# A change to a kernel

A Trainium2 kernel in raw Bass. Each change is traced through the code before it is run; then its result is given, and at the end why.

## The inputs

From the reference program:

~~~python
D_MODEL = 1024
BATCH = 1
SEQ = 512
DEPTH = 1
HEAD_DIM = 64
N_HEADS_SB = 8
N_HEADS_FOX = 8
D_SB = N_HEADS_SB * HEAD_DIM
D_FOX = N_HEADS_FOX * HEAD_DIM
D_MIX = D_SB + D_FOX
D_IN = 3 * D_SB + 3 * D_FOX + N_HEADS_FOX
D_FF = 2816
D_PLE = 256
BLOCK_Q = 128
EPS = 1e-6
FFN_RES_WEIGHT = 0.5
FORGET_BIAS_INIT = 3.0
kernel_name = "hybrid_stickbreak_fox_macaron_block"
_drawn_inputs = setup_inputs
def setup_inputs(seed: int = 0) -> dict:
    key = jax.random.key(seed)
    ks = iter(jax.random.split(key, 32))
    def dense(shape, fan_in):
        return jax.random.normal(next(ks), (DEPTH,) + shape, jnp.float32) * (fan_in ** -0.5)
    def gain(dim):
        return 1.0 + 0.02 * jax.random.normal(next(ks), (DEPTH, dim), jnp.float32)
    inp = {}
    inp["x"] = jax.random.normal(next(ks), (BATCH, SEQ, D_MODEL), jnp.float32)
    inp["p"] = jax.random.normal(next(ks), (DEPTH, BATCH, SEQ, D_PLE), jnp.float32)
    inp["ffn1_pre_g"] = gain(D_MODEL)
    inp["ffn1_w_gate"] = dense((D_MODEL, D_FF), D_MODEL)
    inp["ffn1_w_up"] = dense((D_MODEL, D_FF), D_MODEL)
    inp["ffn1_w_down"] = dense((D_FF, D_MODEL), D_FF)
    inp["ffn1_post_g"] = gain(D_MODEL)
    inp["mix_pre_g"] = gain(D_MODEL)
    inp["w_in"] = dense((D_MODEL, D_IN), D_MODEL)
    inp["b_forget"] = FORGET_BIAS_INIT + 0.5 * jax.random.normal(next(ks), (DEPTH, N_HEADS_FOX), jnp.float32)
    inp["sb_group_g"] = gain(D_SB)
    inp["fox_group_g"] = gain(D_FOX)
    inp["w_out"] = dense((D_MIX, D_MODEL), D_MIX)
    inp["mix_post_g"] = gain(D_MODEL)
    inp["ffn2_pre_g"] = gain(D_MODEL)
    inp["ffn2_w_gate"] = dense((D_MODEL, D_FF), D_MODEL)
    inp["ffn2_w_up"] = dense((D_MODEL, D_FF), D_MODEL)
    inp["ffn2_w_down"] = dense((D_FF, D_MODEL), D_FF)
    inp["ffn2_post_g"] = gain(D_MODEL)
    inp["ple_pre_g"] = gain(D_MODEL)
    inp["w_ple_gate"] = dense((D_MODEL, D_MODEL), D_MODEL)
    inp["w_ple_proj"] = dense((D_PLE, D_MODEL), D_PLE)
    inp["ple_post_g"] = gain(D_MODEL)
    return inp
def setup_inputs(seed=0):
    import zlib
    import numpy as np
    out = dict(_drawn_inputs(seed))
    spreads = {}
    factors = {'ffn1_pre_g': 3.938,
     'ffn1_post_g': 5.565,
     'mix_pre_g': 3.333,
     'sb_group_g': 23.919,
     'fox_group_g': 24.442,
     'mix_post_g': 12.32,
     'ffn2_pre_g': 24.019,
     'ffn2_post_g': 37.685,
     'ple_pre_g': 33.9,
     'ple_post_g': 24.111}
    for name, (base, spread) in spreads.items():
        noise = np.random.default_rng([zlib.crc32(name.encode()), seed]).standard_normal(out[name].shape)
        drawn = base * np.exp(spread * noise) if base else spread * noise
        out[name] = __import__('jax').numpy.asarray(drawn.astype(out[name].dtype))
    for name, factor in factors.items():
        out[name] = (out[name] * factor).astype(out[name].dtype)
    return out
~~~

## The kernel

This version passes the check below. Parts that the changes do not touch are left out, as marked.

~~~python
import concourse.bass as bass
from concourse import mybir
from contextlib import ExitStack
P = 128
SEQ = 512
D = 1024
DC = D // P
FF = 2816
FC = FF // P
HEADS = 8
HD = 64
TILES = HEADS // 2
# ... lines 13 to 69 left out
MIX_V = [u for u, unit in enumerate(MIX_FIRST) if unit is None]
# ... lines 71 to 90 left out
X_PIECE = [i for i, (first, end) in enumerate(X_PIECES) for _ in range(first, end)]
# ... lines 92 to 105 left out
def build(nc, t, out):
# ... lines 107 to 111 left out
    with ExitStack() as ctx:
# ... lines 113 to 126 left out
        scratch = sb("scratch", [P, FC * SEQ])
# ... lines 128 to 151 left out
        xs = {j: scratch[:, (14 + 2 * i) * SEQ:(16 + 2 * i) * SEQ].rearrange("p (k n) -> p k n", n=2 * P)
              for i, j in enumerate((K_T1, K_T3, K_T2, K_U2))}
# ... lines 154 to 206 left out
        w_hi, w_lo, w_used = sem("w_hi"), sem("w_lo"), sem("w_used")
# ... lines 208 to 223 left out
        first_v = sem("first_v")
# ... lines 225 to 229 left out
        l_done, neg_max, p_exp, rcp, p_scaled, pt_done, pt_hi, pt_lo = map(sem, (
            "l_done", "neg_max", "p_exp", "rcp", "p_scaled", "pt_done", "pt_hi", "pt_lo"))
# ... lines 232 to 248 left out
        def _(sp):
# ... lines 250 to 260 left out
            def load_fast(f, q, w):
                par = q % 2
                done = BLOCKS * (FAST * f + q - 2)
                for i, (kind, half) in enumerate(((0, 0), (1, 0), (1, 1), (0, 1))):
# ... lines 265 to 276 left out
            def load_up(f):
# ... lines 278 to 297 left out
                else:
                    def first_unit(u, q, s, kind):
                        load_unit(U_UP[1] + u, u % SLOTS, w[kind][:, 2 * q:2 * q + 2, s * 256:s * 256 + 256], 2)
                    for q in range(4):
                        for i, (s, kind) in enumerate(FIRST_THREE):
# ... lines 303 to 353 left out
            for j, unit in enumerate(MIX_FIRST):
# ... lines 355 to 362 left out
                for k, loaded in enumerate((raw_loaded, raw_loaded_2nd)):
# ... lines 364 to 420 left out
            for i, c in enumerate(LAST_COLS):
# ... lines 422 to 472 left out
        def _(act):
# ... lines 474 to 501 left out
            def factor_halves(n, banks):
                for h, c in enumerate(HALVES):
                    factor(n, 0, banks[h], D, h, c)
            def prep(stage, n, gain, used, between=None):
# ... lines 506 to 508 left out
                for i, k in enumerate(ORDER[stage]):
                    for h, c in enumerate(HALVES if i == 0 else (slice(0, SEQ),)):
# ... lines 511 to 621 left out
            def down(f):
# ... lines 623 to 661 left out
                for m in range(4, 8):
                    if m == 7:
                        act.wait_ge(w_used, base + 8)
                        for h, c in enumerate(HALVES):
                            squares(n, 7, bank[3][:, c], c)
                    else:
                        act.wait_ge(y_done, 6 * f + m)
                        squares(n, m, bank[m - 4][:, :])
                ahead(base, 0, 4, 7)
                if f == 1:
                    act.wait_ge(w_lo, UNITS)
                    e_copy(0)
                factor_halves(n, (bank[4], bank[7]))
            def qk_split(tile, kind):
                first = isinstance(tile, int) and tile == 0
                act.wait_ge(hold_ready, (2, 4)[kind] if first else 6 * tile + (3, 1)[kind])
                q, k, cq = ((q_both, k_twice, 0), (qf_both, kf_twice, 3))[kind]
                for hh in range(2):
                    act.activation(q[hh][halves[hh], :], hold[halves[hh], cq, :], ACT.Copy).then_inc(qk_hi, 1)
                    act.activation(k[hh][halves[hh], :], hold[halves[hh], cq + 1, :], ACT.Copy).then_inc(qk_hi, 1)
            def v_split(tile, kind):
                act.wait_ge(v_t, 2 * tile + kind + 1)
                act.activation(v_r[kind][:, :, :, 0, :], v_source(kind), ACT.Copy).then_inc(v_hi, 1)
            def softplus(hd):
                for b in range(3):
                    e = el[:, 512 * b:512 * b + Z_W[b]]
                    act.wait_ge(z_done, 3 * hd + b + 1)
                    act.activation(e, Z[b][:, 0:Z_W[b]], ACT.Abs).then_inc(absz, 1)
                    act.wait_ge(absz, 3 * hd + b + 1)
                    act.activation(e, e, ACT.Exp, scale=-1.0).then_inc(exp_z, 1)
                    act.wait_ge(exp_z, 3 * hd + b + 1)
                    act.activation(e, e, ACT.Ln, bias=1.0).then_inc(lnz, 1)
                for b in range(3):
                    c = slice(512 * b, 512 * b + Z_W[b])
                    act.wait_ge(sp_full, 3 * hd + b + 1)
                    act.activation(sp_r[0][:, c], spf[:, c], ACT.Copy).then_inc(sp_hi, 1)
            def mixer_start():
                ahead(U_MIX, 0, TILE_UNITS, 7)
                factor(N_MIX_PRE, 0, bank[2], D)
                act.sem_inc(a_exp, 1)
                qk_split(0, 0)
                act.wait_ge(f4_ready, 1)
                act.wait_ge(b_loaded, 16)
                act.activation(fa, fz, ACT.Abs, bias=b_col[:, :]).then_inc(f_act, 1)
                act.wait_ge(f_act, 1)
                act.activation(fa, fa, ACT.Exp, scale=-1.0).then_inc(f_act, 1)
                act.wait_ge(f_act, 2)
                act.activation(fa, fa, ACT.Ln, bias=1.0).then_inc(f_act, 1)
                qk_split(0, 1)
                act.wait_ge(f_step, 4)
                act.wait_ge(f4_zero, 1)
                act.activation(f4[0:HEADS, :], fl, ACT.Copy).then_inc(f_act, 1)
                act.wait_ge(f_act, 4)
                act.activation(f4[64:64 + HEADS, :], plain(f4[0:HEADS, :]), ACT.Copy, scale=-1.0).then_inc(f_act, 1)
                act.wait_ge(f_step, 5)
                act.activation(f4[96:96 + HEADS, :], plain(f4[32:32 + HEADS, :]), ACT.Copy, scale=-1.0).then_inc(f_act, 1)
                softplus(0)
                ahead(U_MIX, 0, TILE_UNITS, 8)
                ahead(U_MIX, 0, TILE_UNITS, 9)
            def mixer_tile(j, more):
                for hh in range(2):
                    hd = 2 * j + hh
                    def part_out(x):
                        for r, b in zip(PART_AT[hh][x // 2], PART_BANKS[hh][x // 2]):
                            if r < EVICTED:
                                act.wait_ge(w_used, U_OUT + r + 1)
                                act.activation(xg[:, 0, PART_ROW[r], :], bank[b][:, :], ACT.Copy).then_inc(part_hi, 1)
                            if (hh, x) != (1, 2):
                                ahead(U_OUT, 0, 0, r)
                    def unit(x):
                        if more:
                            ahead(U_TILE, j, TILE_UNITS, 6 * hh + x)
                        elif x % 2 == 0:
                            part_out(x)
                    def softmax_exp(i, b):
                        lb, at, w = L_AT[b]
                        src = L_BANKS[lb % 2][:, at:at + w]
                        first = 512 * lb + at
                        act.wait_ge(neg_max, 4 * hd + (1, 3, 3, 4)[i])
                        act.activation(pr[:, first:first + w], src, ACT.Exp, bias=stat[:, 0, b:b + 1],
                                       accum_out=stat[:, 1, b:b + 1]).then_inc(p_exp, 1)
                    if hh == 0:
                        v_split(j, 0)
                        if not more:
# ... lines 746 to 753 stand in the diff
                    act.wait_ge(tri_done, hd + 1)
                    for b in range(3):
                        c = slice(512 * b, 512 * b + Z_W[b])
# ... lines 757 to 762 stand in the diff
                    if hh == 0 and more:
                        unit(0)
                        unit(1)
                    if hh == 1 and not more:
                        unit(0)
                    unit(2)
                    unit(3)
                    if hh == 1 and more:
                        qk_split(j + 1, 0)
                    def out_copy(kind):
                        act.wait_ge(o_done, 2 * hd + kind + 2)
                        act.activation(o_sum[halves[hh], kind, :], O_BANK[halves[0], :], ACT.Copy).then_inc(o_half, 1)
                    def out_hi(kind, gain):
                        if hh == 0:
                            return
                        act.wait_ge(o_added, 2 * hd + kind + 2)
                        g = gains[:, ds(GAIN_AT[gain] + j, 1)]
                        act.activation(oT[0][:, ds(j + 4 * kind, 1), :], o_sum[:, kind, :].unsqueeze(1), ACT.Copy,
                                       scale=g).then_inc(o_hi, 1)
                        act.wait_ge(added, ADD_AT[N_SB] + 2 * j + kind)
                        act.activation(o_sq, o_sum[:, kind, :], ACT.Square).then_inc(squared, 1)
                    out_copy(0)
                    for b in range(3):
                        c = slice(512 * b, 512 * b + Z_W[b])
                        act.wait_ge(pt_done, 3 * hd + b + 1)
                        act.activation(pt_r[0][:, c], PT_BANKS[b][:, 0:Z_W[b]],
                                       ACT.Copy).then_inc(pt_hi, 1)
                    if hh == 0:
                        softplus(hd + 1)
                        unit(4)
                        unit(5)
                        out_copy(1)
                    else:
                        if more:
                            qk_split(j + 1, 1)
                            unit(4)
                        out_hi(0, "sb_group_g")
                        if not more:
                            for r in PART_AT[1][1] + PART_AT[1][2]:
                                ahead(U_OUT, 0, 0, r)
                        unit(5)
                        out_copy(1)
                        if more:
                            softplus(hd + 1)
                        out_hi(1, "fox_group_g")
            first_w = t["ffn1_w_gate"][0].rearrange("(k p) n -> p k n", p=P)[:, 0:2, 0:256]
            act.dma_start(w_raw[:, 0, :].rearrange("p (k n) -> p k n", k=2), first_w).then_inc(raw_loaded[0], 16)
            act.dma_start(gains[:, :], t["gains"]).then_inc(gains_loaded, 16)
            act.preload_act_table_set("natural_log_exp_and_others")
            def early(base, stride):
                def between(k):
                    if k >= 2:
                        ahead(base, 0, stride, k - 2)
                return between
            def beside_x(k):
                if k == 0:
                    act.wait_ge(wf_zero, 1)
                    act.wait_ge(wf_loaded, 16)
                    act.activation(wf_part[0], wf_raw, ACT.Copy).then_inc(wf_hi, 1)
                else:
                    ahead(U_MIX, 0, TILE_UNITS, k - 1)
            def first_hi(k):
                g = GAIN_AT["ffn1_pre_g"]
                act.wait_ge(x_loaded[X_PIECE[k]], 16)
                if k == 0:
                    act.wait_ge(gains_loaded, 16)
                act.activation(xg[:, 0, k, :], xT[:, k, :], ACT.Copy, scale=gains[:, g + k:g + k + 1]).then_inc(xg_hi, 1)
            def first_square(k):
                squares(N_FFN1_PRE, k, xT[:, k, :])
            split_hi(0, 0)
            first_hi(0)
            first_hi(1)
            split_hi(1, 1)
            first_square(0)
            split_hi(2, 2)
            first_hi(2)
            first_hi(3)
            split_hi(3, 3)
            for k in range(1, 4):
                first_square(k)
# ... lines 843 to 857 left out
            for i in range(DC // 2):
# ... lines 859 to 864 left out
                for a in range(2):
                    m = 2 * i + a
                    for h, c in enumerate(HALVES if m == DC - 1 else (slice(0, SEQ),)):
# ... lines 868 to 896 left out
            for b in range(TB):
# ... lines 898 to 912 left out
                if last:
                    square(2 * b)
                    for i, c in enumerate(LAST_COLS):
# ... lines 916 to 927 left out
        def _(dve):
# ... lines 929 to 948 left out
            def add_last_two(n):
                for h, c in enumerate(HALVES):
# ... lines 951 to 958 left out
            def low(stage, i, gain):
                g = GAIN_AT[gain]
                k = ORDER[stage][i]
                for h, c in enumerate(HALVES if i == 0 else (slice(0, SEQ),)):
# ... lines 963 to 965 left out
            def into_x(stage, n, gain, source, pre_gain, between=None):
# ... lines 967 to 978 left out
                for h, c in enumerate(HALVES):
# ... lines 980 to 1222 left out
                q, k, low, cq = ((q_both, k_twice, k_low, 0), (qf_both, kf_twice, k_aug, 3))[kind]
                for hh in range(2):
                    dve.wait_ge(qk_hi, 8 * tile + (4 * kind + 2 * hh + 1))
                    dve.tensor_tensor(q[hh][others[hh], :], hold[halves[hh], cq, :], plain(q[hh][halves[hh], :]),
                                      SUB).then_inc(qk_lo, 1)
                    dve.wait_ge(qk_hi, 8 * tile + (4 * kind + 2 * hh + 2))
                    dve.tensor_tensor(low[hh][halves[hh], :], hold[halves[hh], cq + 1, :], plain(k[hh][halves[hh], :]),
                                      SUB).then_inc(qk_lo, 1)
            def v_split(tile, kind):
                dve.wait_ge(v_hi, 2 * tile + kind + 1)
                dve.tensor_tensor(v_r[kind][:, :, :, 1, :], v_source(kind), plain(v_r[kind][:, :, :, 0, :]),
                                  SUB).then_inc(v_lo, 1)
            def softplus(hd, b):
                c = slice(512 * b, 512 * b + Z_W[b])
                dve.wait_ge(lnz, 3 * hd + b + 1)
                dve.scalar_tensor_tensor(spf[:, c], Z[b][:, 0:Z_W[b]], 0.0, el[:, c], MAX, ADD).then_inc(sp_full, 1)
            def softplus_lo(hd):
                for b in range(3):
                    c = slice(512 * b, 512 * b + Z_W[b])
                    dve.wait_ge(sp_hi, 3 * hd + b + 1)
                    dve.tensor_tensor(sp_r[1][:, c], spf[:, c], plain(sp_r[0][:, c]), SUB).then_inc(sp_lo, 1)
            def mixer_start():
                ahead(U_MIX, 0, TILE_UNITS, 7)
                dve.memset(scan_ones, 1.0).then_inc(f_step, 1)
                def hold_pair(cp):
                    dve.wait_ge(w_used, U_MIX + MIX_FIRST.index((ORDER[1][-1] // 2, cp)) + 1)
                    for c in MIX_PAIRS[cp]:
                        hold_tile_column(c, bank[MIX_BANK[c]][:, :])
                dve.wait_ge(f_done, 1)
                dve.tensor_copy(fl, bank[3][32:32 + HEADS, :]).then_inc(f_half, 1)
                dve.wait_ge(f_half, 1)
                dve.tensor_tensor(fz, bank[3][0:HEADS, :], fl, ADD).then_inc(f_half, 1)
                dve.wait_ge(f_half, 2)
                dve.wait_ge(rms_ready, SUM_AT[N_MIX_PRE] + 1)
                dve.tensor_tensor(fz, fz, rms[0:HEADS, 0, :], MUL).then_inc(f4_ready, 1)
                hold_pair(1)
                dve.sem_inc(o_added, 1)
                qk_split(0, 0)
                hold_pair(0)
                dve.wait_ge(f4_ready, 1)
                dve.wait_ge(f_act, 3)
                dve.tensor_scalar(fz, fz, b_col[:, :], 0.0, ADD, MIN).then_inc(f_step, 1)
                dve.wait_ge(f_step, 2)
                dve.tensor_tensor(fz, fz, fa, SUB).then_inc(f_step, 1)
                dve.wait_ge(f_step, 3)
                dve.tensor_tensor_scan(fl, scan_ones, fz, 0.0, MUL, ADD).then_inc(f_step, 1)
                dve.wait_ge(f_act, 4)
                dve.wait_ge(f_step, 4)
                dve.tensor_tensor(f4[32:32 + HEADS, :], fl, plain(f4[0:HEADS, :]), SUB).then_inc(f_step, 1)
                qk_split(0, 1)
                dve.wait_ge(w_used, U_MIX + MIX_V[1] + 1)
                hold_tile_column(2, bank[MIX_BANK[2]][:, :], first_v)
                for b in range(3):
                    softplus(0, b)
                softplus_lo(0)
                ahead(U_MIX, 0, TILE_UNITS, 8)
                ahead(U_MIX, 0, TILE_UNITS, 9)
                dve.memset(acc[:, 0, :], 0.0).then_inc(acc_zero, 1)
                dve.memset(acc[:, 1, :], 0.0).then_inc(acc_zero, 1)
            def mixer_tile(j, more):
                for hh in range(2):
                    hd = 2 * j + hh
                    def part_out(x):
                        for r, b in zip(PART_AT[hh][x // 2], PART_BANKS[hh][x // 2]):
                            row = PART_ROW[r]
                            if r < EVICTED:
                                dve.wait_ge(part_hi, r + 1)
                                dve.tensor_tensor(xg[:, 1, row, :], bank[b][:, :], plain(xg[:, 0, row, :]), SUB).then_inc(part_lo, 1)
                            if (hh, x) != (1, 2):
                                ahead(U_OUT, 0, 0, r)
                    def unit(x):
                        if more:
                            ahead(U_TILE, j, TILE_UNITS, 6 * hh + x)
                        elif x % 2 == 0:
                            part_out(x)
                    def project_out(g):
                        if more or (hh, g) == (0, 0):
                            dve.wait_ge(w_used, U_TILE + 6 * hh + 2 * g + 2 + TILE_UNITS * j)
                            hold_tile_column(TILE_COLS[hh][g], G_BANK[:, :])
                    def softmax_max(b):
# ... lines 1303 to 1313 stand in the diff
                        dve.wait_ge(p_exp, 4 * hd + i + 1)
                        dve.reciprocal(stat[:, 2, b:b + 1], stat[:, 1, b:b + 1]).then_inc(rcp, 1)
                        dve.wait_ge(rcp, 4 * hd + i + 1)
                        dve.tensor_scalar(pr[:, c], pr[:, c], stat[:, 2, b:b + 1], None, MUL).then_inc(p_scaled, 1)
                    if hh == 0:
                        v_split(j, 0)
                        if not more:
# ... lines 1321 to 1337 stand in the diff
                    if hh == 0 and more:
                        unit(0)
                        unit(1)
                    if hh == 1 and not more:
                        unit(0)
                    unit(2)
                    project_out(1)
                    unit(3)
                    if hh == 1 and more:
                        qk_split(j + 1, 0)
                    def out_sum(kind):
                        dve.wait_ge(o_half, 2 * hd + kind + 1)
                        dve.tensor_tensor(o_sum[halves[hh], kind, :], O_BANK[halves[1], :], o_sum[halves[hh], kind, :],
                                          ADD).then_inc(o_added, 1)
                    def out_lo(kind, gain):
                        if hh == 0:
                            return
                        dve.wait_ge(o_hi, 2 * j + kind + 1)
                        dve.scalar_tensor_tensor(oT[1][:, ds(j + 4 * kind, 1), :].squeeze(1), o_sum[:, kind, :],
                                                 gains[:, ds(GAIN_AT[gain] + j, 1)],
                                                 plain(oT[0][:, ds(j + 4 * kind, 1), :].squeeze(1)), MUL, SUB).then_inc(o_out, 1)
                        add_out(j, kind)
                    out_sum(0)
                    for b in range(3):
                        c = slice(512 * b, 512 * b + Z_W[b])
                        dve.wait_ge(pt_hi, 3 * hd + b + 1)
                        dve.tensor_tensor(pt_r[1][:, c], PT_BANKS[b][:, 0:Z_W[b]],
                                          plain(pt_r[0][:, c]), SUB).then_inc(pt_lo, 1)
                    if hh == 0:
                        softplus(hd + 1, 0)
                        softplus(hd + 1, 1)
                        project_out(2)
                        softplus(hd + 1, 2)
                        softplus_lo(hd + 1)
                        unit(4)
                        unit(5)
                        out_sum(1)
                    else:
                        if more:
                            qk_split(j + 1, 1)
                            unit(4)
                        project_out(2)
                        out_lo(0, "sb_group_g")
                        if not more:
                            for r in PART_AT[1][1] + PART_AT[1][2]:
                                ahead(U_OUT, 0, 0, r)
                        unit(5)
                        out_sum(1)
                        if more:
                            for b in range(3):
                                softplus(hd + 1, b)
                            softplus_lo(hd + 1)
                        out_lo(1, "fox_group_g")
            def first_lo(k):
                g = GAIN_AT["ffn1_pre_g"]
                dve.wait_ge(xg_hi, k + 1)
                dve.scalar_tensor_tensor(xg[:, 1, k, :], xT[:, k, :], gains[:, g + k:g + k + 1],
                                         plain(xg[:, 0, k, :]), MUL, SUB).then_inc(xg_lo, 1)
            dve.wait_ge(gains_loaded, 16)
            lo_of(1, 0)
            first_lo(0)
            first_lo(1)
            lo_of(2, 1)
            lo_of(3, 2)
            first_lo(2)
            first_lo(3)
            lo_of(4, 3)
            for k in range(1, 4):
                add(N_FFN1_PRE, k)
            for k in range(4, DC):
                first_lo(k)
                ahead(U_UP[0], 0, STEP_UNITS, k - 4)
                add(N_FFN1_PRE, k)
            for j in range(4, EARLY):
                ahead(U_UP[0], 0, STEP_UNITS, j)
            for name in ("ffn1_post_g", "ffn2_post_g"):
                post = gains[:, GAIN_AT[name]:GAIN_AT[name] + DC]
                dve.tensor_scalar(post, post, -0.5, None, MUL).then_inc(gains_halved, 1)
            up(0)
            down(0)
# ... lines 1418 to 1424 left out
            for i in range(DC // 2):
# ... lines 1426 to 1446 left out
                for a in range(2):
# ... lines 1448 to 1452 left out
                    for h, c in enumerate(HALVES if split else (slice(0, SEQ),)):
# ... lines 1454 to 1474 left out
            for b in range(TB):
# ... lines 1476 to 1491 left out
                if last:
                    r = 2 * b + 1
                    for i, c in enumerate(LAST_COLS):
# ... lines 1495 to 1520 left out
        def _(pe):
# ... lines 1522 to 1527 left out
            def first_blocks(stage, dsts, slot, cols):
                k = ORDER[stage][0]
                for h, c in enumerate(HALVES if stage else (slice(0, SEQ),)):
# ... lines 1531 to 1549 left out
            def sum_halves(n, banks):
                pe.wait_ge(added, ADD_AT[n + 1])
                for h, c in enumerate(HALVES):
                    pe.matmul(banks[h][:, c], ones[:, :], acc[:, 0, c], start=True, stop=False, skip_group_check=True)
                if n == N_MIX_POST:
                    pe.wait_ge(squared, SQ_AT[n] + 7)
                    for h, c in enumerate(HALVES):
                        pe.matmul(banks[h][:, c], ones[:, :], sq[:, 0, c], start=False, stop=False, skip_group_check=True)
                for h, c in enumerate(HALVES):
# ... lines 1559 to 1762 left out
                f_gate((2,))
                mix(7, 1)
                sum_rows(N_MIX_PRE, bank[2])
                f_gate((3,)).then_inc(f_done, 1)
                mix(8, 0)
                mix(8, 1)
                for kk in range(4):
                    mix_v(9, kk)
                first_scores(0, 0)
                pe.wait_ge(f4_ready, 1)
            def first_scores(tile, hh):
                pe.wait_ge(k_doubled, 32 * tile + 32)
                pe.wait_ge(qk_lo, 8 * tile + 2 + 2 * hh)
                pe.wait_ge(a_exp, 6 * tile + 3 * hh + 1)
                for b in range(3):
                    for c in Z_BANKS[b]:
                        _, at, w = Z_AT[c]
                        dst = Z[b][:, at:at + w]
                        for k in (k_twice, k_low):
                            pe.matmul(dst, k[hh][:, c * P:(c + 1) * P], q_both[hh][:, c * P:SEQ],
                                      start=at == 0 and k is k_twice, stop=False, skip_group_check=True)
                    masked = P * len(Z_BANKS[b])
                    pe.matmul(Z[b][:, 0:masked], ident_r, mask_sb[:, 0:masked], start=False, stop=True,
                              skip_group_check=True).then_inc(z_done, 1)
            def v_transpose(kind):
                c, b = ((2, T_BANK), (5, O_BANK))[kind]
                for s in range(TB):
                    last = pe.transpose(b[:, s * P:(s + 1) * P], hold[:, c, s * P:(s + 1) * P], ident[:, :])
                last.then_inc(v_t, 1)
            def mixer_tile(j, more):
                for hh in range(2):
                    hd = 2 * j + hh
                    def project(g, halves=(0, 1)):
                        if not more and (hh, g) != (0, 0):
                            return
                        for kh in halves:
                            x = 6 * hh + 2 * g + kh
                            pe.wait_ge(w_lo, U_TILE + x + 1 + TILE_UNITS * j)
                            if kh == 0:
                                pe.wait_ge(hold_ready, 4 + 3 * hh + g + 6 * j)
                            for kk in range(4):
                                k = 4 * kh + kk
                                last = blocks(G_BANK[:, :], (U_TILE + x) % SLOTS, P * kk, xg[:, 0, k, :], xg[:, 1, k, :],
                                              k == 0, k == DC - 1)
                            last.then_inc(w_used, 1)
                    def parts(x):
                        if more:
                            return
                        for r, b in zip(PART_AT[hh][x], PART_BANKS[hh][x]):
                            pe.wait_ge(w_lo, U_OUT + r + 1)
                            if b == 7:
                                pe.wait_ge(v_lo, 2 * TILES - 1)
                            if b == 0:
                                pe.wait_ge(a_exp, 3 * hd + 2)
                            if r == 0:
                                pe.wait_ge(hold_ready, 6 * TILES - 1)
                                pe.wait_ge(o_out, 2 * TILES - 3)
                            if r in BANK4_FREE:
                                pe.wait_ge(part_lo, BANK4_FREE[r])
                            for k in range(TILES - 1):
                                last = blocks(bank[b][:, :], (U_OUT + r) % SLOTS, P * k, oT[0][:, k, :], oT[1][:, k, :],
                                              k == 0, k == TILES - 2)
                            last.then_inc(w_used, 1)
                    def logits(b):
                        lb, at, w = L_AT[b]
                        lbank = L_BANKS[lb % 2]
                        dst = lbank[:, at:at + w]
                        pe.matmul(dst, qf_both[hh][:, b * P:(b + 1) * P], kf_twice[hh][:, 0:w], start=at == 0, stop=False,
                                  skip_group_check=True)
                        last = pe.matmul(dst, q_aug[hh][:, b * P:(b + 1) * P], k_aug[hh][:, 0:w], start=False, stop=False,
                                         skip_group_check=True)
                        if b == 2:
                            return last
                        first = 2 * P if b == 0 else at + b * P
                        return pe.matmul(lbank[:, first:at + (b + 1) * P], ident_r, mask_fx[:, 0:at + (b + 1) * P - first],
                                         start=False, stop=True, skip_group_check=True)
                    def first_logits():
                        pe.wait_ge(first_v, 1)
                        pe.wait_ge(qk_lo, 8 * j + 6 + 2 * hh)
                        pe.wait_ge(fx_doubled[hh], 64 * j + 64)
# ... lines 1843 to 1858 stand in the diff
                        for jc in range(c, TB):
                            jb, jat, jw = Z_AT[jc]
                            off = at + (jc - c) * P
                            lhs = tri_r if jc == c else full_r
                            for part in range(2):
# ... lines 1864 to 1876 stand in the diff
                            b, at, w = Z_AT[c]
                            first = 512 * b + at
                            v = v_cols[kind][:, (2 * c + hh) * P:(2 * c + hh + 1) * P]
                            for part in range(2):
                                last = pe.matmul(O_BANK[:, c * P:SEQ], v, a[part][:, first:first + w], start=c == 0 and part == 0,
                                                 stop=c == TB - 1 and part == 1, skip_group_check=True)
                        last.then_inc(o_done, 1)
                    pe.wait_ge(a_lo, 3 * hd + 3)
                    pe.wait_ge(o_added, 2 * hd + 1)
                    if hh == 0:
                        pe.wait_ge(v_lo, 2 * j + 2)
                    weigh(0, sp_r)
                    pe.wait_ge(p_scaled, 4 * hd + 4)
                    for b in range(3):
                        tbank = PT_BANKS[b]
                        if tbank is T_BANK and not more:
                            pe.wait_ge(part_lo, T_PART[hh])
                        for c in Z_BANKS[b]:
                            _, at, w = Z_AT[c]
                            for q in range(c, TB):
                                lb, lat, _ = L_AT[q]
                                first = 512 * lb + lat + c * P
                                last = pe.transpose(tbank[:, at + (q - c) * P:at + (q - c + 1) * P],
                                                    pr[:, first:first + P], ident[:, :])
                        last.then_inc(pt_done, 1)
                    if hh == 0:
                        first_scores(j, 1)
                    project(2)
                    parts(2)
                    pe.wait_ge(pt_lo, 3 * hd + 3)
                    pe.wait_ge(o_added, 2 * hd + 2)
                    weigh(1, pt_r)
                    if hh == 1 and more:
                        first_scores(j + 1, 0)
            pe.wait_ge(consts, 1)
            keep_busy(14, bank[0])
            pe.wait_ge(consts, IDENT)
            up(0, 0)
            down(0)
            pe.wait_ge(pad_zero, 10)
            mixer_start()
            pe.sem_inc(o_done, 1)
            for j in range(TILES):
                mixer_tile(j, j < TILES - 1)
            def first_halves(i):
                banks = bank[4 * (i % 2):4 * (i % 2) + 4]
                u = pair_unit(i, 0)
                if i == 0:
                    pe.wait_ge(o_out, 2 * TILES - 1)
                if i >= 2:
                    pe.wait_ge(y_out, 2 * i - 2)
                pe.wait_ge(w_lo, u + 1)
                for a in range(2):
                    if i:
                        pe.wait_ge(part_lo, EVICTED)
                        for part in range(2):
                            pe.matmul(banks[a][:, :], ident_r, xg[:, part, 2 * i + a, :], start=part == 0, stop=False,
                                      skip_group_check=True)
                    last = blocks(banks[a][:, :], u % SLOTS, P * a, oT[0][:, TILES - 1, :], oT[1][:, TILES - 1, :],
                                  False, True)
                last.then_inc(w_used, 1)
            def second_halves(i):
                banks = bank[4 * (i % 2):4 * (i % 2) + 4]
                if i == 0:
                    pe.wait_ge(o_out, 2 * TILES)
                if i == 1:
                    pe.wait_ge(ln_done, SUM_AT[N_FOX] + 1)
                if i == DC // 2 - 1:
                    slots = [pair_unit(i, 1 + q) % SLOTS for q in range(2)]
                    for k in range(TILES):
                        q, kk = divmod(k, 2)
                        pe.wait_ge(w_lo, pair_unit(i, 1 + q) + 1)
                        last = blocks(banks[2][:, :], slots[q], 2 * P * kk, oT[0][:, TILES + k, :], oT[1][:, TILES + k, :],
                                      k == 0, k == TILES - 1)
                    last.then_inc(fox_done, 1)
                    pe.wait_ge(y_out, DC - 3)
                    for h, c in enumerate(HALVES):
                        for k in range(TILES):
                            q, kk = divmod(k, 2)
                            last = blocks(LAST_Y[h][:, c], slots[q], 2 * P * kk + P, oT[0][:, TILES + k, c],
# ... lines 1957 to 2048 left out
~~~

## The check

Each version is built for the chip and then run in the instruction-level simulator with its race detector on. The run must end, and the outputs must be finite and agree with the reference within bounds. A version can fail by a data race, a semaphore race, a deadlock, NaN or inf, wrong values, a read of memory that it has not written, or a refusal by the build. The simulator fills memory that was never written with NaN and refuses most reads of bytes that still belong to an earlier tile.

## Change 1, to the kernel above

~~~diff
--- before.py
+++ after.py
@@ -746,8 +746,6 @@
                             ahead(U_TILE, j, TILE_UNITS, 0)
                             ahead(U_TILE, j, TILE_UNITS, 1)
                             unit(0)
-                    for i, b in enumerate((3, 2, 0)):
-                        softmax_exp(i, b)
                     if hh == 1 and more:
                         unit(0)
                         unit(1)
@@ -757,6 +755,8 @@
                         act.activation(el[:, c], Z[b][:, 0:Z_W[b]], ACT.Exp).then_inc(a_exp, 1)
                         act.wait_ge(a_exp, 3 * hd + b + 2)
                         act.activation(sp_r[0][:, c], el[:, c], ACT.Copy).then_inc(a_hi, 1)
+                    for i, b in enumerate((3, 2, 0)):
+                        softmax_exp(i, b)
                     softmax_exp(3, 1)
                     if hh == 0:
                         v_split(j, 1)
@@ -1303,11 +1303,6 @@
                         lb, at, w = L_AT[b]
                         dve.reduce_max(stat[:, 0, b:b + 1], L_BANKS[lb % 2][:, at:at + w], AX, negate=True).then_inc(neg_max, 1)
                     project_out(0)
-                    dve.wait_ge(l_done, 3 * hd + 1)
-                    softmax_max(3)
-                    dve.wait_ge(l_done, 3 * hd + 2)
-                    softmax_max(2)
-                    softmax_max(0)
                     def normalise(i, b):
                         lb, at, w = L_AT[b]
                         c = slice(512 * lb + at, 512 * lb + at + w)
@@ -1321,17 +1316,22 @@
                             ahead(U_TILE, j, TILE_UNITS, 0)
                             ahead(U_TILE, j, TILE_UNITS, 1)
                             unit(0)
-                    for i, b in enumerate((3, 2, 0)):
-                        normalise(i, b)
                     if hh == 1 and more:
                         unit(0)
                         unit(1)
-                    dve.wait_ge(l_done, 3 * hd + 3)
-                    softmax_max(1)
                     for b in range(3):
                         c = slice(512 * b, 512 * b + Z_W[b])
                         dve.wait_ge(a_hi, 3 * hd + b + 1)
                         dve.tensor_tensor(sp_r[1][:, c], el[:, c], plain(sp_r[0][:, c]), SUB).then_inc(a_lo, 1)
+                    dve.wait_ge(l_done, 3 * hd + 1)
+                    softmax_max(3)
+                    dve.wait_ge(l_done, 3 * hd + 2)
+                    softmax_max(2)
+                    softmax_max(0)
+                    for i, b in enumerate((3, 2, 0)):
+                        normalise(i, b)
+                    dve.wait_ge(l_done, 3 * hd + 3)
+                    softmax_max(1)
                     normalise(3, 1)
                     if hh == 0:
                         v_split(j, 1)
@@ -1843,16 +1843,10 @@
                         logits(3).then_inc(l_done, 1)
                         logits(2)
                         logits(0).then_inc(l_done, 1)
-                    if hh == 1 and not more:
-                        first_logits()
                     project(0)
-                    if hh == 1:
-                        parts(0)
-                    if hh == 0 or more:
-                        first_logits()
                     if hh == 0:
                         v_transpose(0)
-                        parts(0)
+                    parts(0)
                     pe.wait_ge(sp_lo, 3 * hd + 3)
                     for c in range(TB):
                         b, at, w = Z_AT[c]
@@ -1864,13 +1858,14 @@
                                 last = pe.matmul(Z[b][:, off:off + jw], lhs, sp_r[part][:, 512 * jb + jat:512 * jb + jat + jw],
                                                  start=False, stop=(jc == TB - 1 and part == 1), skip_group_check=True)
                     last.then_inc(tri_done, 1)
-                    pe.wait_ge(p_exp, 4 * hd + 1)
-                    logits(1).then_inc(l_done, 1)
+                    first_logits()
                     if hh == 0:
                         pe.wait_ge(hold_ready, 6 * j + 5)
                         pe.wait_ge(o_added, 2 * hd + 1)
                         v_transpose(1)
                     project(1)
+                    pe.wait_ge(p_exp, 4 * hd + 1)
+                    logits(1).then_inc(l_done, 1)
                     parts(1)
                     def weigh(kind, a):
                         for c in range(TB):
~~~

### Trace

1. The diff, hunk by hunk.
   - ACT, first and second hunks: `softmax_exp` for b=3,2,0 moves from before the `tri_done` wait to after the `a_exp`/`a_hi` loop. It touches `pr`, `stat`, the L banks, `neg_max` and `p_exp`.
   - DVE, first and second hunks: the `l_done` waits, `softmax_max` and `normalise` for 3,2,0 move behind the `a_lo` loop, and `softmax_max(1)` goes behind them.
   - PE, first hunk: `first_logits()` leaves both places ahead of the triangle matmuls; `v_transpose(0)` and `parts(0)` now follow `project(0)` directly.
   - PE, second hunk: `first_logits()` comes after `tri_done`. `logits(1)` and its `p_exp` wait move behind `v_transpose(1)` and `project(1)`.

2. ACT and DVE order around the softmax. Could the moved waits close a cycle? For hd=0, PE issues triangle, then `first_logits` (`l_done` 1, 2). ACT waits `tri_done` 1, does the three exps and copies, then waits `neg_max` 1. DVE does the `a_lo` loop, waits `l_done` 1, gives `neg_max` 1. ACT gives `p_exp` 1, on which PE waits before `logits(1)`. The third `l_done` then releases `softmax_max(1)`, `neg_max` 4 and `p_exp` 4. The counts 4*hd+(1,3,3,4) keep their order, since the maxima still run 3,2,0,1. No cycle here.

3. `logits(1)` now stands behind `project(1)`. Does `project(1)` need something ACT or DVE makes only after `l_done` 3? At hh=0 with `more`, x=2,3 need `w_lo` up to U_TILE+4. `unit(0)` and `unit(1)` come after `normalise(3, 1)`. The body of `ahead` is left out; the start splits units 0 to 3 and then calls `ahead(..., k - 4)` from 0, which fits a lead of four. With that lead, units 2 and 3 come from `ahead(U_MIX, ..., 8)` and 9, already issued in `mixer_start`. At hh=1, x=8,9 come from units 4 and 5 of hh=0. The printed code shows no cycle.

4. `v_transpose(1)` waits `hold_ready` 6*j+5 and `o_added` 2*hd+1. `project_out(0)` at hh=0 still heads the DVE's tile and supplies the former before any moved wait; `o_added` 1 for tile 0 is the `sem_inc` in `mixer_start`. Both close.

5. The last tile, `parts(0)` before `first_logits`. At hh=0 it waits `hold_ready` 23 and `o_out` 5, both from tile 2 or earlier; a bank 7 part also waits `v_lo` 7, given by `v_split(3, 0)`, which follows `v_transpose(0)`. The DVE reaches that with no logits needed. The bank tables are left out, so an L bank among the parts cannot be tested; the printed special cases name banks 0, 4 and 7.

6. Waits that left with the block. `first_logits` opens with `pe.wait_ge(first_v, 1)`, `qk_lo` and `fx_doubled`. The latter two serve the logits. Who needs `first_v`? It is raised by `hold_tile_column(2, bank[MIX_BANK[2]][:, :], first_v)`, the write of `hold` column 2 for tile 0. `v_transpose(0)` picks `((2, T_BANK), (5, O_BANK))[0]`, so it reads `hold[:, 2, ...]`. Before, at hh=0, `first_logits()` stood ahead of it on PE and carried the wait. Now it stands behind the triangle.

7. Does another wait order that read? On later tiles `project(0)` waits `hold_ready` 4+6*j: for j=1 that is 10, reached by the last of the six columns per tile, so column 2 is covered. For j=0 it is 4. The four come from `hold_pair(1)` and `hold_pair(0)`; `qk_split(0, ...)` accepts 2 and 4 for the two q/k pairs, so these are columns 0, 1, 3, 4. Column 2 raises `first_v` instead.

8. Other PE waits before the read in tile 0: `k_doubled` 32, `qk_lo` 2 (from `qk_split(0, 0)`, ahead of the column 2 write), `a_exp` 1 (an ACT `sem_inc`), `f4_ready` 1 (earlier still), and `w_lo` U_TILE+2 in `project(0)`. With the lead of step 3, U_TILE+2 comes from `ahead(U_MIX, 0, TILE_UNITS, 7)`, the DVE's first statement in `mixer_start`, before the write. `sp_lo` 3, later than the write, is awaited only after `v_transpose(0)`. The engines are independent processors ordered only by semaphores (the Trainium skill, "Trainium Architecture — The Big Picture"). PE's earlier `mix_v` produces the bank that DVE copies; it does not wait for the copy.

9. Consequence: a VectorE write of `hold` column 2 and a TensorE read of it have nothing between them. The DVE must first get through `qk_split(0, 1)`, behind the ACT forget-gate chain, so a stale read is possible too; the race holds whatever the timing.

10. Forecast: the unordered pair in tile 0 exists on every schedule and ranks first; unwritten `hold` data, or wrong values, would follow only if the transpose actually arrives early. No deadlock shows. The race detector should report a data race on `hold`.

Verdict before the run: it fails with a data race (chance of passing: 6 in 100).

### Result

The version failed with a data race.

~~~text
RaceCondition: Single-core race (core 0)
READ(scratch) without proper synchronization with prior op WRITE(scratch) which is DVE instruction #348, but this READ is only synchronized with DVE instructions through #339.
Prior Instruction I-3424 : DVE TensorScalarPtr wait:S[w_used]>=78 out=[dt.float32@scratch_set+1024:[[11264, 128], [1, 512]]] in=[dt.float32@bank7_set:[[512, 128], [1, 512]], 1, dt.float32@rms_set:[[1024, 128], [1, 512]]] op0=AluOpType.mult reverse0=False op1=AluOpType.mult reverse1=False apply_transpose=False is_tensor_scalar_addr=False is_scalar_tensor_tensor=True is_tensor_tensor_scan=False negate_second_output=False  update:S[first_v]++1
Current Instruction I-7269 :  PE Matmult out=[dt.float32@bank7_set:[[512, 128], [1, 128]]] in=[dt.float32@ident_set:[[128, 128], [1, 128]], dt.float32@scratch_set+1024:[[11264, 128], [1, 128]]] start_tensor_calc=True stop_tensor_calc=True is_transpose=True tile_size=(128, 128) tile_position=(0, 0) 
~~~

## Trying a fix

Steps 6 to 9 found this: I-7269 is the tile 0 transpose of `hold` column 2, I-3424 the DVE write that raises `first_v`. bank7 also appears in both instructions. The wait must precede `v_transpose(0)`; the moved softmax work can stay.

~~~diff
--- before.py
+++ after.py
@@ -1846,4 +1846,5 @@
                     project(0)
                     if hh == 0:
+                        pe.wait_ge(first_v, 1)
                         v_transpose(0)
                     parts(0)
~~~

The wait orders the `hold` column 2 write, and the DVE's read of bank 7, before the first transpose. The DVE raises `first_v` in `mixer_start`, before `softplus(0, b)`, so it needs nothing that PE issues after this point, and later tiles pass it at once. The main risk is a second fault hidden by the first: the bank tables and the SP queue are left out, and the last tile's `parts(0)` now precedes `first_logits()`. Chance of passing: 86 in 100.

The patched version passed the check.

The run confirms that the wait before `v_transpose(0)` closes the race and that the simulator found no second fault; the patched version was not run on a chip. It cures the fault and keeps every move of the change. No needed overlap is given up: TensorE awaits `sp_lo` 3, raised after the column 2 write, right afterwards in tile 0. The `first_v` wait inside `first_logits()` is now redundant, but harmless.

## Why change 1 failed

The deciding rule is that only semaphores order the engines (the Trainium skill, "Trainium Architecture — The Big Picture"). Before the change, the wait inside `first_logits()` protected the transpose. Results on a chip can be harmed: the transpose may read stale columns, and its write can also meet the VectorE read of bank 7, a collision by the Trainium skill's PSUM page. How often is not known.

The trace in hindsight. Steps 6 to 9 decided it, and they hold.

Step 5 is false in "both from tile 2 or earlier". `hold_ready` is 4 after the start and gains 6 in each of tiles 0 to 2, so 22; the 23rd comes from `project_out(0)` in the last tile itself. It still precedes the moved waits, so the closure stands. `o_out` 5 is indeed from tile 2.

Steps 3 and 8 rested on an assumed lead of four in the left-out `ahead`. The result settles step 8's part: the `w_lo` wait did not reach the write, TensorE being ordered only through #339. Step 5's bank tables stayed unseen; the patched version passing shows no deadlock in the simulator.

To carry over. When a block of instructions is moved later on its queue, list every wait it carries and check whether instructions that used to follow it, here `v_transpose(0)`, relied on one of them, above all for a first trip whose data is counted on its own semaphore.
